# A change to a kernel

A Trainium2 kernel in Tile. Each change is traced through the code before it is run; then its result is given, and at the end why.

## The inputs

From the reference program:

~~~python
D_MODEL = 1024
BATCH = 1
SEQ = 256
DEPTH = 2
N_MIXERS = 2
HEAD_DIM = 64
N_HEADS = D_MODEL // HEAD_DIM
N_RWKV = (DEPTH + 1) // 2
N_MOBA = DEPTH // 2
DECAY_LORA = max(32, int(round(1.8 * D_MODEL ** 0.5 / 32)) * 32)
AAA_LORA = max(32, int(round(1.8 * D_MODEL ** 0.5 / 32)) * 32)
GATE_LORA = max(32, int(round(0.6 * D_MODEL ** 0.8 / 32)) * 32)
GN_EPS = HEAD_DIM * 1e-5
MOBA_BLOCK = 256
MOBA_TOPK = 3
Q_CHUNK = 128
ROPE_THETA = 10000.0
D_FF = -(-8 * D_MODEL // (3 * 256)) * 256
ALPHA = (2 * DEPTH) ** 0.25
BETA = (8 * DEPTH) ** -0.25
LN_EPS = 1e-5
kernel_name = 'rwkv7_moba_deepnorm_hybrid'
_drawn_inputs = setup_inputs
def setup_inputs(seed: int = 0) -> dict:
    key = jax.random.key(seed)
    ks = iter(jax.random.split(key, 32))
    C, H, N, F = D_MODEL, N_HEADS, HEAD_DIM, D_FF
    nrm = lambda shape, s: jax.random.normal(next(ks), shape, jnp.float32) * s
    return {
        'x': nrm((BATCH, SEQ, C), 1.0),
        'rwkv_mu': jax.random.uniform(next(ks), (N_RWKV, 6, C), jnp.float32),
        'rwkv_w_rkv': nrm((N_RWKV, 3, C, C), C ** -0.5),
        'rwkv_w0': jax.random.uniform(next(ks), (N_RWKV, C), jnp.float32, -5.0, 0.5),
        'rwkv_w1': nrm((N_RWKV, C, DECAY_LORA), C ** -0.5),
        'rwkv_w2': nrm((N_RWKV, DECAY_LORA, C), 0.5 * DECAY_LORA ** -0.5),
        'rwkv_a0': nrm((N_RWKV, C), 0.1),
        'rwkv_a1': nrm((N_RWKV, C, AAA_LORA), C ** -0.5),
        'rwkv_a2': nrm((N_RWKV, AAA_LORA, C), 0.5 * AAA_LORA ** -0.5),
        'rwkv_g1': nrm((N_RWKV, C, GATE_LORA), C ** -0.5),
        'rwkv_g2': nrm((N_RWKV, GATE_LORA, C), GATE_LORA ** -0.5),
        'rwkv_k_k': 0.85 + nrm((N_RWKV, C), 0.05),
        'rwkv_k_a': 1.0 + nrm((N_RWKV, C), 0.05),
        'rwkv_r_k': nrm((N_RWKV, H, N), 0.1),
        'rwkv_gn_g': 1.0 + nrm((N_RWKV, C), 0.05),
        'rwkv_gn_b': nrm((N_RWKV, C), 0.02),
        'rwkv_w_o': nrm((N_RWKV, C, C), BETA * C ** -0.5),
        'moba_w_qkv': nrm((N_MOBA, C, 3 * C), C ** -0.5),
        'moba_w_o': nrm((N_MOBA, C, C), BETA * C ** -0.5),
        'ffn_w_in': nrm((DEPTH, C, 2 * F), C ** -0.5),
        'ffn_w_down': nrm((DEPTH, F, C), BETA * F ** -0.5),
        'ln_mix_g': 1.0 + nrm((DEPTH, C), 0.05),
        'ln_mix_b': nrm((DEPTH, C), 0.02),
        'ln_ffn_g': 1.0 + nrm((DEPTH, C), 0.05),
        'ln_ffn_b': nrm((DEPTH, C), 0.02),
    }
def setup_inputs(seed=0):
    import zlib
    import numpy as np
    out = dict(_drawn_inputs(seed))
    spreads = {}
    factors = {'rwkv_w1': 8.0,
     'rwkv_w2': 8.0,
     'rwkv_a0': 6.288,
     'rwkv_k_k': 8.0,
     'rwkv_k_a': 5.326,
     'rwkv_gn_g': 6.049,
     'rwkv_gn_b': 8.0}
    for name, (base, spread) in spreads.items():
        noise = np.random.default_rng([zlib.crc32(name.encode()), seed]).standard_normal(out[name].shape)
        drawn = base * np.exp(spread * noise) if base else spread * noise
        out[name] = __import__('jax').numpy.asarray(drawn.astype(out[name].dtype))
    for name, factor in factors.items():
        out[name] = (out[name] * factor).astype(out[name].dtype)
    return out
~~~

## The kernel

This version passes the check below. Parts that the changes do not touch are left out, as marked.

~~~python
import math
from contextlib import ExitStack
import concourse.bass as bass
import concourse.tile as tile
from concourse import mybir
from concourse._compat import with_exitstack
F32 = mybir.dt.float32
F32R = mybir.dt.float32r
AF = mybir.ActivationFunctionType
ALU = mybir.AluOpType
AX = mybir.AxisListType
PSUM = bass.MemoryType.PSUM
D = 1024
T = 256
H = 16
HD = 64
KT = D // 128
FF = 2816
NJ = FF // 128
C = 64
NC = T // C
ALPHA = 4.0 ** 0.25
LN_EPS = 1e-5
GN_EPS = HD * 1e-5
DEC = math.exp(-0.5)
SCALE = HD ** -0.5
HALF = (slice(0, 64), slice(64, 128))
TOK = (slice(0, 128), slice(128, 256))
NSLOT = 25
RAW, SPL = 3, 4
FIRST = 2
TAIL = 4
AHEAD = 0.2
INFLIGHT = 3
TICK, WARM = 10.24 / 3, 3060
MARGIN = 0.9
FILLS = (2, 2, 2, 2, 1, 1, 1, 1)
FILLI = (0, 0, 0, 0)
FREE = 8
LAG = 2
KPS = 4
W2AT = 1
SELAT = 5
SPLITR = True
LATE = 0.93
FENCE = True
GQ = -1
GW = "T"
HELD = 0
RING = True
CUTS = (tuple(slice(*x) for x in ((0, 512), (512, 1024))), tuple(slice(*x) for x in ((0, 512), (512, 1024))),
        tuple(slice(*x) for x in ((512, 1024), (0, 512))))
OFF = ('ka', 'kb1', 'xxv')
MIXR = 'dve'
MIXA = "dve"
BON = 'pool'
BONW = 'g'
ORDERED = False
PL = {'wo0': [0, 1, 2, 3, 4, 5, 6, 7, 8, 9, 10, 11], 'qkv': [0, 1, 2, 3, 4, 5, 6, 7], 'wo1': [4, 5, 6, 7], 'v': [0, 1, 2, 3, 4, 5, 6, 7], 'in1': [2, 3]}
LD = {}
MIXV = 'dve'
MIXG = 'pool'
def LEADS(specs):
    res, n = {}, {}
    for i, x in enumerate(specs):
        k = n[x[0]] = n.get(x[0], -1) + 1
        if x[0] in LD:
            a, b, c = LD[x[0]]
            if a <= k < b:
                res[i] = c
    return res
def POOLED(specs):
    res, n = set(), {}
    for i, x in enumerate(specs):
        k = n[x[0]] = n.get(x[0], -1) + 1
        if k in PL.get(x[0], ()):
            res.add(i)
    return res
MU, W0, A0, KK, KA, RK, GNG, GNB = 0, 48, 56, 64, 72, 80, 88, 96
ORDER = mybir.DependencyInfo(mybir.DependencyClass.NoSync, mybir.DependencyReason.DATA)
class Stream:
    def __init__(self, engines, wp, slot, specs, I, gates):
        self.sync, self.act, self.dve, self.pool = engines
        self.pooled, self.hold = POOLED(specs), {}
        self.lead = LEADS(specs)
        self.wp, self.slot, self.specs, self.I, self.gates = wp, slot, specs, I, gates
        self.nl = self.nu = 0
        self.raw, self.sp, self.freed, self.done, self.ring = {}, {}, {}, {}, []
        self.split = [Event() for _ in specs]
        self.used = [Event() for _ in range(len(specs) + 1)]
    def load(self, upto):
        while self.nl < len(self.specs) and (self.nl < upto or self.specs[self.nl][1] == "native"):
# ... lines 93 to 96 left out
            else:
                raw = self.wp.tile([128, 1024], F32, tag="raw", name=f"raw{i}", bufs=RAW)
# ... lines 99 to 106 left out
    def run(self):
        for i, (name, kind, a, b, rows, src) in enumerate(self.specs):
# ... lines 109 to 115 left out
            if kind in ("native", "raw"):
                self.sp[i] = r
                self.I.reach(self.split[i], r)
                continue
            hl = []
            for t in ("hi", "lo")[:1 if kind in ("stack", "cast") else 2]:
                if kind in ("keep", "cast"):
                    x = self.slot([1024], f"{t}{i}", F32R)
                else:
                    x = self.wp.tile([128, 1024], F32R, tag=t, name=f"{t}{i}", bufs=SPL)
# ... lines 126 to 133 left out
            if kind in ("stack", "cast"):
                (self.pool.tensor_copy if kind == "cast" else self.act.copy)(out=hl[0], in_=r)
                yield hl[0]
                x = slice(rows // 3 * 2, rows)
                if kind == "stack":
                    (self.pool if i in self.pooled else self.dve).tensor_tensor(hl[0][x], r[x], hl[0][x].bitcast(F32), ALU.subtract)
                self.freed[i] = self.I.clk.ready(hl[0])
                self.sp[i] = hl
                self.I.reach(self.split[i], hl[0])
                continue
            n = 2 if name == "wo0" else 1
            c = b // n
            for j in range(n):
                self.act.copy(out=hl[0][:, :, j * c:(j + 1) * c], in_=r[:, :, j * c:(j + 1) * c])
                yield hl[0][:, :, j * c:(j + 1) * c]
                (self.pool if i in self.pooled else self.dve).tensor_tensor(hl[1][:, :, j * c:(j + 1) * c], r[:, :, j * c:(j + 1) * c],
                                       hl[0][:, :, j * c:(j + 1) * c].bitcast(F32), ALU.subtract)
            self.freed[i] = self.I.clk.ready(hl[1])
            self.sp[i] = hl
            self.I.reach(self.split[i], hl[1])
    def get(self, name):
        n = self.nu
        assert self.specs[n][0] == name, (self.specs[n][0], name)
        self.nu += 1
        self.I.reach(self.used[n])
        self.done[n - 1] = self.I.clk.free.get("PE", 0.0)
        self.freed.setdefault(n - 1, self.done[n - 1])
        yield self.split[n]
        return self.sp.pop(n)
TABLES = {AF.Sigmoid: ("sigmoid",), AF.Tanh: ("sigmoid", "exp", "silu"), AF.Exp: ("exp",), AF.Sqrt: ("sqrt",),
          AF.Silu: ("silu",)}
class Clock:
    def __init__(self):
        self.free, self.written, self.floor = {"DMA": 0.0, "ACT": 0.6, "POOL": 0.6}, {}, 0.0
        self.queue = 0.584
        self.table, self.ordered = None, ORDERED
        self.columns = {}
    @staticmethod
    def region(x):
        pitch, n = x.ap[0]
        p0, lo = divmod(x.offset, pitch)
        dims = sorted(((st, m) for st, m in x.ap[1:] if m > 1), reverse=True)
        span = [1 + sum((m - 1) * st for st, m in dims[i:]) for i in range(2)]
        period = dims[0][0] if dims and span[1] < dims[0][0] else 0
        return x.name, (p0, p0 + n, lo, lo + span[0], period, lo % period if period else 0, span[1])
    @staticmethod
    def meets(a, b):
        if a[0] >= b[1] or b[0] >= a[1] or a[2] >= b[3] or b[2] >= a[3]:
            return False
        if a[4] and a[4] == b[4]:
            d = (b[5] - a[5]) % a[4]
            return d < a[6] or a[4] - d < b[6]
        return True
    def ready(self, *aps):
        t = 0.0
        for x in aps:
            name, r = self.region(x)
            t = max([t] + [w for q, w in self.written.get(name, ()) if self.meets(q, r)])
        return t
    def write(self, x, t):
        name, r = self.region(x)
        old = [q for q in self.written.get(name, ()) if not (r[0] <= q[0][0] and q[0][1] <= r[1] and r[2] <= q[0][2]
                                                             and q[0][3] <= r[3] and not r[4])]
        self.written[name] = [q for q in old if q[0] != r] + [(r, t)]
    def low(self, t):
        tick = int(t / TICK)
        return self.columns.get(tick, 0.0) < MARGIN * WARM * (t / TICK - tick)
# ... lines 201 to 248 left out
class Engine:
    def __init__(self, tc, eng, name, clk):
        self.tc, self.eng, self.name, self.clk, self.last, self.held = tc, eng, name, clk, None, None
    def __getattr__(self, op):
        f = getattr(self.eng, op)
        def call(*args, **kw):
            ins = f(*args, **kw).ins
            self.clk.charge(self.name, op, args, kw)
            if op != "dma_start":
                held = self.last if self.clk.ordered else self.held
                if held is not None:
                    self.tc.add_manual_dep(ins, held.name, ORDER, reason="order of issue")
                self.last = ins
        return call
    def fence(self):
        if FENCE:
            self.held = self.last
class Event:
    def __init__(self):
        self.t = None
class Issue:
    def __init__(self, clk):
        self.clk, self.now, self.parts, self.n = clk, 0.0, [], 0
    def add(self, rank, gen, thin=False):
        self.parts.append([rank, self.n, 0.0, gen, self.clk.floor, thin])
        self.n += 1
    def reach(self, ev, *aps):
        ev.t = max(self.now, self.clk.ready(*aps))
    def idle(self, eng):
        return lambda: self.clk.free.get(eng, 0.0) - AHEAD
    def after(self, aps, fn, *args, rank=0):
        def part():
            yield aps
            fn(*args)
        self.add(rank, part())
    def when(self, y):
        if isinstance(y, Event):
            return y.t
        if callable(y):
            return y()
        if isinstance(y, (int, float)):
            return y
        return self.clk.ready(*(y if isinstance(y, (tuple, list)) else (y,)))
# ... lines 292 to 304 left out
def weight_specs(a):
    specs = []
    def s1(name, key, idx, kind="split", cols=128):
        specs.append((name, kind, KT, cols, 128, a[key][idx]))
    def s2(name, key, cb, kind="split"):
        for q in range(4):
            specs.append((name, kind, 2, 512, 128, a[key][cb * 4 + q]))
    def ffn(i):
        for n in range(2 * FIRST):
            specs.append((f"in{i}", "split", 4, 256, 128, a[f"w_if{i}"][n]))
        for j in range(FIRST, NJ):
            for u in range(2):
                s1(f"in{i}", f"w_in{i}", (j - FIRST) * 2 + u)
            if LAG <= j < NJ - TAIL + LAG:
                specs.append((f"down{i}", "split", 1, 1024, 128, a[f"w_dn{i}"][j - LAG]))
        for j in range(NJ - TAIL, NJ):
            specs.append((f"down{i}", "keep", 1, 1024, 128, a[f"w_dn{i}"][j]))
    for p in range(KT):
# ... lines 323 to 348 left out
def trunk(ctx, tc, a, out):
# ... lines 350 to 352 left out
    pe, sync = Engine(tc, nc.tensor, "PE", clk), Engine(tc, nc.sync, "SP", clk)
    const = ctx.enter_context(tc.tile_pool(name="const", bufs=1))
    wp = ctx.enter_context(tc.tile_pool(name="wp", bufs=2))
    sm = ctx.enter_context(tc.tile_pool(name="sm", bufs=2))
    tp = ctx.enter_context(tc.tile_pool(name="tp", bufs=NSLOT))
    pp = ctx.enter_context(tc.tile_pool(name="pp", bufs=8, space=PSUM))
    l0 = ctx.enter_context(ExitStack())
    early = ctx.enter_context(ExitStack())
    ep = early.enter_context(tc.tile_pool(name="ep", bufs=8))
    uid = [0]
    def nm(s):
        uid[0] += 1
        return f"{s}{uid[0]}"
    def bank(name):
        return pp.tile([128, 512], F32, tag="ps", name=nm(name))
    def slot(shape, name, dtype=F32):
        return tp.tile([128] + shape, dtype, tag="t4", name=nm(name))
    def early_slot(shape, name, dtype=F32):
        return ep.tile([128] + shape, dtype, tag="e4", name=nm(name))
    def half_slot(name, dtype=F32):
        return sm.tile([128, 2, T], dtype, tag="w2", name=nm(name), bufs=6)
    I = Issue(clk)
    E = {}
    def ev(name):
        return E.setdefault(name, Event())
    W = Stream((sync, act, dve, pool), wp, slot, weight_specs(a), I, {"wo0": ev(GW), **({"qkv": ev(f"hs0{NJ - 1 - GQ}")} if GQ >= 0 else {})})
    for i in range(2):
        at = [n for n, x in enumerate(W.specs) if x[0] == f"in{i}"][0]
        nxt = [n for n in range(at + 2 * FIRST, len(W.specs)) if W.specs[n][1] == "split"]
        for n in range(2 * FIRST):
            W.hold[nxt[n]] = ev(f"held{i}{n}")
    def mm(ps, lhsT, rhs, start, stop, **kw):
        pe.matmul(ps, lhsT, rhs, start=start, stop=stop, **kw)
    def tr(ps, src):
        pe.transpose(ps, src, ident)
    def table(fn, after):
        t = sm.tile([128, 1], F32, tag="tbl", name=nm("tbl"))
        act.activation(t, after, fn, bias=eps_ln, scale=0.0)
    eps_ln = const.tile([128, 1], F32, name="eps_ln")
    pool.memset(eps_ln, LN_EPS)
    eps_gn = const.tile([128, 1], F32, name="eps_gn")
    pool.memset(eps_gn, GN_EPS)
    table(AF.Sigmoid, eps_ln)
    vec = const.tile([128, 104], F32, name="vec")
# ... lines 397 to 408 left out
    cst = const.tile([128, 514], F32, name="cst")
# ... lines 410 to 413 left out
    ommu = const.tile([128, 48], F32, name="ommu")
    dve.tensor_scalar(ommu, vec[:, 0:48], -1.0, 1.0, ALU.mult, ALU.add)
    omka = const.tile([128, 8], F32, name="omka")
    dve.tensor_scalar(omka, vec[:, KA:KA + 8], -1.0, 1.0, ALU.mult, ALU.add)
    selrk = const.tile([128, KT, 2], F32, name="selrk")
    def pieces(new=slot):
        return [(new([4, T], "xhi", F32R), new([4, T], "xlo", F32R)) for _ in range(2)]
    def split(hi, lo, src, done=None, eng=dve):
        yield src
        act.copy(out=hi, in_=src)
        yield hi
        eng.tensor_tensor(lo, src, hi.bitcast(F32), ALU.subtract)
        if done is not None:
            done()
    def count(n, fn):
        left = [n]
        def call():
            left[0] -= 1
            if left[0] == 0:
                fn()
        return call
    def c4(x):
        return x.rearrange("p a (c t) -> p a c t", c=NC)
    def on(name):
        return pool if name in OFF else dve
    def a2(ps):
        return ps.rearrange("p (a t) -> p a t", a=2)
    def mm_s1(ps, w, xs, name=None):
        n = 0
        for k in range(KT):
            if name is not None and k % 2 == 0:
                yield ev(f"{name}{k // 2}")
            xh, xl = xs[k // 4]
            for ww, xx in ((w[0], xh), (w[1], xh), (w[0], xl)):
                mm(ps, ww[:, k, :], xx[:, k % 4, :], start=(n == 0), stop=(n == 3 * KT - 1))
                n += 1
            if k % 4 == 3:
                yield 0.0
    def mm_s2(ps, w, xs, k0, half, first, last):
        n = 0
        for kk in range(2):
            xh, xl = xs[(k0 + kk) // 4]
            k = (k0 + kk) % 4
            for ww, xx in ((w[0], xh), (w[1], xh), (w[0], xl)):
                mm(ps, xx[:, k, TOK[half]], ww[:, kk, :], start=(first and n == 0), stop=(last and n == 5))
                n += 1
    def load_gb(g_, b_):
        res = []
        for src in (g_, b_):
            t = slot([D], "gb")
            act.dma_start(t, bass.AP(tensor=src.tensor, offset=src.offset, ap=[[0, 128], [1, D]]))
            res.append(t)
        return res
    def turn(src, q, name):
        ps = bank(name)
        for k in range(4):
            tr(ps[:, k * 128:(k + 1) * 128], src[:, (q * 4 + k) * 128:(q * 4 + k + 1) * 128])
        return ps.rearrange("p (k t) -> p k t", k=4)
    def layer_norm(hps, x, gb, cuts, done):
        g, b = gb
        st = sm.tile([128, 3, 6], F32, tag="lnst", name=nm("lnst"))
# ... lines 475 to 479 left out
        mv = sm.tile([128, 2], F32, tag="lnmv", name=nm("lnmv"))
        dve.bn_aggr(mv, st[:, :len(cuts), :])
        rs = sm.tile([128, 1], F32, tag="lnrs", name=nm("lnrs"))
# ... lines 483 to 487 left out
        for cb in range(2):
            sl = slice(cb * 512, cb * 512 + 512)
            if cb == 1:
                dve.scalar_tensor_tensor(x[:, sl], x[:, sl], mv[:, 0:1], g[:, sl], ALU.subtract, ALU.mult)
# ... lines 492 to 494 left out
    def norm_and_turn(ev_in, hps, x, gb, xs, half, done, cuts):
        yield ev_in
        fin = count(2, lambda: I.reach(done, xs[0][1][:, :, TOK[half]], xs[1][1][:, :, TOK[half]]))
        def turned(q):
            def part():
                yield x[:, q * 512:(q + 1) * 512]
                v = turn(x, q, "tr")
                I.add(1, split(xs[q][0][:, :, TOK[half]], xs[q][1][:, :, TOK[half]], v, done=fin))
            I.add(1, part())
        yield from layer_norm(hps, x, gb, cuts, turned)
    mixed = {}
    xx = [slot([4, T], "xx") for _ in range(2)]
    def shifts():
        for u in range(4):
            q, o = u // 2, (u % 2) * 2
            yield xT[q][:, o:o + 2, :]
            pool.tensor_tensor(xx[q][:, o:o + 2, :], xT[q][:, o:o + 2, 0:T], xT[q][:, o:o + 2, 1:T + 1], ALU.subtract)
    raws = {}
    def mix(rank, name, n, new=None, first=False, eng=dve):
        xs = mixed[name] = pieces(new) if new is not None else [slot([4, T], "mix") for _ in range(2)]
        left = count(4, lambda: I.reach(ev(name), *(p for x in xs for p in (x if new is not None else (x,)))))
        def fin(u):
            I.reach(ev(f"{name}{u}"), *(x[:, (u % 2) * 2:(u % 2) * 2 + 2, :] for x in (xs[u // 2] if new is not None else xs[u // 2:u // 2 + 1])))
            left()
# ... lines 519 to 548 left out
        for u in range(4):
            I.add(rank, part(u))
    av, Ev = [slot([4, T], "a") for _ in range(2)], [slot([4, T], "E") for _ in range(2)]
    G, Gi = [slot([4, NC, C + 1], "G") for _ in range(2)], Ev
    GC = const.tile([128, KT, NC], F32, name="GC")
    def lora():
# ... lines 555 to 562 left out
        for k in range(KT):
            mm(ps, w1a1[:, k, :], xT[k // 4][:, k % 4, 1:T + 1], start=(k == 0), stop=False)
        yield mw
        for k in range(KT):
            mm(ps, mw[:, k, :], xx[k // 4][:, k % 4, :], start=False, stop=(k == KT - 1))
        I.add(1, gate(0, ps))
        I.add(1, gate(1, ps))
    def gate(n, ps):
        hr = sm.tile([128, T], F32R, tag="lr", name=nm("lr"))
        yield ps
        if n == 0:
            src = sm.tile([128, T], F32, tag="lf", name=nm("lf"), bufs=1)
            for h in HALF:
                act.activation(src[h], ps[:64], AF.Tanh)
            yield src
            act.copy(out=hr, in_=src)
        else:
            src = ps
            for h in HALF:
                act.copy(out=hr[h], in_=ps[64:])
        yield hr
        dve.tensor_tensor(hr[64:], src[64:], hr[64:].bitcast(F32), ALU.subtract)
        lst, col, done = ((Ev, W0, "w"), (av, A0, "a"))[n]
        def sigmoid(u, ps):
            for j in range(2):
                p = u * 2 + j
                act.activation(lst[p // 4][:, p % 4, :], ps[:, j * T:(j + 1) * T], AF.Sigmoid,
                               bias=vec[:, col + p:col + p + 1], scale=1.0)
            if u % 2 == 1:
                I.reach(ev(f"{done}{u // 2}"), lst[u // 2])
# ... lines 593 to 595 left out
        for u in range(4):
            zp = bank("z")
            for j in range(2):
                p = u * 2 + j
                zj, cols = zp[:, j * T:(j + 1) * T], slice(p * 128, (p + 1) * 128)
                mm(zj, hi[:, cols], hr, True, False)
                mm(zj, lo[:64, cols], hr[:64], False, True)
            I.after(zp, sigmoid, u, zp)
            yield 0.0
    def decays(g):
# ... lines 606 to 619 left out
    AR = [slot([2, NC, 2, C], "AR") for _ in range(4)]
    nsq, ksrc = [], {}
    def norms(u):
# ... lines 623 to 632 left out
        for hf in range(2):
            for j in range(2):
                h = hf * 16 + (u * 2 + j) * 2
                mm(nsq[0][:, h:h + 2], sq[:, j, TOK[hf]], sel2, True, True)
        I.reach(ev(f"ss{u}"), nsq[0])
    rn = const.tile([128, 32], F32, name="rn")
    rnT = const.tile([48, T], F32R, name="rnT")
    def rnorms():
# ... lines 641 to 652 left out
        yield ps[:16, :T]
        act.copy(out=rnT[:16], in_=ps[:16, :T])
        yield rnT[:16]
        dve.tensor_tensor(rnT[32:], ps[:16, :T], rnT[:16].bitcast(F32), ALU.subtract)
        I.reach(ev("rn"), rnT)
    def weigh(u):
# ... lines 659 to 667 left out
        for j, x in enumerate(ksrc[u]):
            js = slice(0, 2) if len(ksrc[u]) == 1 else j
            dve.tensor_tensor(kg[g][:, o:o + 2, :][:, js], x, w[:, js], ALU.mult)
        I.reach(ev(f"ka{u}"), kg[g][:, o:o + 2, :])
        yield ev(f"G{g}")
        yield I.idle("DVE")
        for hp in range(2):
            r = HALF[hp]
            on(f"kb{hp}").tensor_tensor(KB[u][r, :, :, hp, :], c4(kg[g][r, o:o + 2, :]), c4(Gi[g][r, o:o + 2, :]), ALU.mult)
        yield I.idle("DVE")
        on("av").tensor_tensor(av[g][:, o:o + 2, :], av[g][:, o:o + 2, :], Gi[g][:, o:o + 2, :], ALU.mult)
        I.reach(ev(f"kd{u}"), KB[u], av[g][:, o:o + 2, :])
    SC = SCh = None
    BKt = [slot([2, 2, NC, C], "BKt") for _ in range(4)]
    KB = [slot([2, NC, 2, C], "KB") for _ in range(4)]
    sb = const.tile([128, 2, 16], F32, name="sb")
    rk = {}
    def keys(q):
# ... lines 686 to 688 left out
        for j in range(2):
            mm(rb[:, j * T:(j + 1) * T], lora2[2][0][:, q * 2 + j, :], rnT, True, True)
        kk = kkr[g][:, o:o + 2, :]
        yield rb
        dve.tensor_tensor(kk, kk, a2(rb), ALU.mult)
        yield ev(f"G{g}")
        for j in range(2):
            dve.scalar_tensor_tensor(AR[q][:, j, :, 0, :], kkr[g][:, o + j, :].rearrange("p (c t) -> p c t", c=NC),
                                     -1.0, G[g][:, o + j, :, 0:C], ALU.mult, ALU.mult)
        yield ev(f"kd{q}")
        for hp in range(2):
            r = HALF[hp]
            on(f"kk{hp}").tensor_tensor(KB[q][r, :, :, 1 - hp, :], c4(kkr[g][r, o:o + 2, :]), c4(av[g][r, o:o + 2, :]), ALU.mult)
        I.reach(ev(f"kb{q}"), KB[q], AR[q][:, :, :, 0, :])
    def receptance(q, ps):
        g, o = q // 2, (q % 2) * 2
        yield ps
        yield ev(f"G{g}")
        r = a2(ps)
        dve.tensor_tensor(AR[q][:, :, :, 1, :], c4(r), G[g][:, o:o + 2, :, 1:C + 1], ALU.mult)
        I.reach(ev(f"ar{q}"), AR[q][:, :, :, 1, :])
        yield ev(f"ka{q}")
        yield I.idle("DVE")
        rk[q] = half_slot("rk")
        dve.tensor_tensor(rk[q], r, kg[g][:, o:o + 2, :], ALU.mult)
        I.reach(ev(f"rk{q}"), rk[q])
    def scores(q):
        yield ev(f"kb{q}")
        yield ev(f"ar{q}")
        yield ev("SC")
        fin = count(4, lambda: I.reach(ev(f"sc{q}"), SC[:, :, q * 2:q * 2 + 2]))
        def done(j, hp, ps):
            dve.tensor_tensor(SC[:, hp, q * 2 + j], ps.rearrange("p (c t) -> p c t", c=NC),
                              mask[:, None, :].to_broadcast([128, NC, 128]), ALU.mult)
            fin()
        for j in range(2):
            for hp in range(2):
                rs = HALF[hp]
                ps = bank("sc")
                for c in range(NC):
                    mm(ps[:, c * 128:(c + 1) * 128], KB[q][rs, j, c].rearrange("p o t -> p (o t)"),
                       AR[q][rs, j, c].rearrange("p o t -> p (o t)"), True, True)
                I.after(ps, done, j, hp, ps)
                yield 0.0
    def transposed(q):
        yield ev(f"sc{q}")
        def done(j, ps):
            act.copy(out=BKt[q][:, j].rearrange("p a c t -> p c a t"), in_=ps.rearrange("p (c a t) -> p c a t", c=NC, a=2))
        for j in range(2):
            ps = bank("bkt")
            for c in range(NC):
                tr(ps[:, c * 128:(c + 1) * 128], KB[q][:, j, c].rearrange("p o t -> p (o t)"))
            I.after(ps, done, j, ps)
            yield 0.0
    def bonus_sums():
        ps = bank("bonus")
        for q in range(4):
            yield ev(f"rk{q}")
            for hf in range(2):
                for j in range(2):
                    p = q * 2 + j
                    mm(ps[:, hf * 16 + p * 2:hf * 16 + p * 2 + 2], rk[q][:, j, TOK[hf]], selrk[:, p, :], True, True)
        yield ps[:, :32]
        act.copy(out=sb, in_=ps[:, :32].rearrange("p (a h) -> p a h", a=2))
        I.reach(ev("sb"), sb)
    def blk(hp, d, d2):
        r = 64 * (1 - hp) + 32 * d
        return SCh[r:r + 32, hp, :, 32 * d2:32 * d2 + 32]
    def inverse():
        LT, TT, TN = slot([32, 32], "LT"), slot([32, 32], "TT"), slot([32, 32], "TN")
        tmp = sm.tile([128, 256], F32, tag="tmp", name="tmp", bufs=1)
# ... lines 760 to 784 left out
        for hp in range(2):
            I.add(4, merge(hp, TN, nps, tps), True)
        for hp in range(2):
            r = 64 * (1 - hp)
            dve.transpose(TN[r:r + 32].rearrange("t h s -> t s h"), TT[32 * hp:32 * hp + 32])
            I.reach(ev(f"TN{hp}"), TN[r:r + 32])
            yield I.idle("DVE")
        for d in (1, 0):
            for hp in range(2):
                q = 2 * d + hp
                dve.transpose(blk(hp, d, d).rearrange("s h t -> s t h"),
                              TT[32 * q:32 * q + 32].rearrange("p s t -> p t s"))
                I.reach(ev(f"back{d}{hp}"), blk(hp, d, d))
                yield I.idle("DVE")
    ready = count(4, lambda: I.reach(ev("T"), SC))
    def merge(hp, TN, nps, tps):
        r = 64 * (1 - hp)
        lo, hi = slice(r, r + 32), slice(r + 32, r + 64)
        parts = [(q, slice(q * 16, q * 16 + 16)) for q in range(2)]
        yield ev(f"TN{hp}")
        for q, hs in parts:
            for i in range(16):
                mm(nps[q][hi, i * 32:(i + 1) * 32], blk(hp, 0, 1)[:, q * 16 + i, :], TN[lo, q * 16 + i, :], True, True)
            I.after(nps[q][hi], lambda q, hs: act.copy(out=TN[hi, hs, :], in_=nps[q][hi].rearrange("p (h s) -> p h s", h=16)), q, hs)
        yield from fill(FILLI[hp])
        yield ev(f"back1{hp}")
        def done(q, hs):
            act.copy(out=blk(hp, 0, 1)[:, hs, :], in_=tps[q][lo].rearrange("p (h s) -> p h s", h=16))
            ready()
        for q, hs in parts:
            yield TN[hi, hs, :]
            for i in range(16):
                mm(tps[q][lo, i * 32:(i + 1) * 32], TN[hi, q * 16 + i, :], blk(hp, 1, 1)[:, q * 16 + i, :], True, True)
            I.after(tps[q][lo], done, q, hs)
        yield from fill(FILLI[2 + hp])
    vt = [slot([D], "v") for _ in range(2)]
    UV = [slot([2, KT, HD], "UV") for _ in range(NC)]
    yt = [slot([H, HD], "y") for _ in range(2)]
    filled = [0]
    def fill(n=1):
        for _ in range(n):
            k = filled[0]
            if k == 16 - FREE:
                return
            filled[0] += 1
            I.reach(ev(f"go{k}"))
            yield ev(f"fill{k}")
    def recurrence():
        S, zs, sp, fins = [None, None], [None, None], [None, None], {}
        group = [(f, i, f * 4 + i, slice(i * 64, (i + 1) * 64)) for f in range(2) for i in range(4)]
        def each(f):
            for i in range(4):
                for hp in range(2):
                    yield i, f * 4 + i, slice(i * 64, (i + 1) * 64), hp, HALF[hp], HALF[1 - hp]
        def z_done(f, z):
            zs[f] = sm.tile([128, 4, HD], F32, tag="zs", name=nm("zs"))
            act.copy(out=zs[f], in_=z[:, :256].rearrange("p (h d) -> p h d", h=4))
            I.reach(ev(f"zs{f}"), zs[f])
        def step_z(f, c):
            if c > 0:
                yield S[f]
            z = bank("z")
            for i, p, ds, hp, vr, ur in each(f):
                mm(z[ur, ds], SC[vr, hp, p, c, 0:64], UV[c][vr, hp, p, :], start=True, stop=(c == 0))
                if c > 0:
                    mm(z[ur, ds], AR[p // 2][vr, p % 2, c, 0, :], S[f][vr, i, :], start=False, stop=True)
            E[f"zs{f}"] = Event()
            I.after(z[:, :256], z_done, f, z)
        def u_done(f, c, u):
            for hp, cp in ((0, dve.tensor_copy), (1, act.copy)):
                ur = HALF[1 - hp]
                cp(out=UV[c][ur, hp, f * 4:f * 4 + 4, :], in_=u[ur, :256].rearrange("p (h d) -> p h d", h=4))
            I.reach(ev(f"u{f}"), UV[c][:, :, f * 4:f * 4 + 4, :])
        def step_u(f, c):
            yield ev(f"zs{f}")
            u = bank("u")
            for i, p, ds, hp, vr, ur in each(f):
                mm(u[ur, ds], SC[ur, hp, p, c, 0:64], zs[f][ur, i, :], True, True)
            E[f"u{f}"] = Event()
            I.after(u[:, :256], u_done, f, c, u)
        def s_done(f, c, s):
            Sn = sm.tile([128, 4, HD], F32, tag=f"S{f}", name=nm("S"))
            sv = s[:, :256].rearrange("p (a d) -> p a d", a=4)
            gc = GC[:, f * 4:f * 4 + 4, c:c + 1].to_broadcast([128, 4, HD])
            if c == 0:
                dve.tensor_tensor(Sn, sv, gc, ALU.mult)
            else:
                dve.tensor_tensor(Sn, sv, S[f], ALU.add)
                dve.tensor_tensor(Sn, Sn, gc, ALU.mult)
            S[f] = Sn
            I.reach(ev(f"S{f}"), Sn)
        def step_s(f, c):
            yield ev(f"u{f}")
            s = bank("s")
            for i, p, ds, hp, vr, ur in each(f):
                mm(s[vr, ds], BKt[p // 2][:, p % 2, hp, c, :], UV[c][:, hp, p, :], True, True)
            E[f"S{f}"] = Event()
            I.after(s[:, :256], s_done, f, c, s)
        def y_done(f, c, y):
            y3 = yt[c // 2].rearrange("p (h a) d -> p a h d", a=2)
            for hp in range(2):
                act.copy(out=y3[HALF[c % 2], hp, f * 4:f * 4 + 4], in_=y[HALF[hp], :256].rearrange("p (h d) -> p h d", h=4))
            fins[f, c // 2]()
        def step_y(f, c, Sc):
            yield ev(f"u{f}")
            if c % 2 == 0:
                fins[f, c // 2] = count(2, lambda: I.reach(ev(f"y{c // 2}{f}"), yt[c // 2]))
            y = bank("y")
            for i, p, ds, hp, vr, ur in each(f):
                if c > 0:
                    mm(y[vr, ds], AR[p // 2][vr, p % 2, c, 1, :], Sc[vr, i, :], start=True, stop=False)
                mm(y[vr, ds], SC[:, hp, p, c, 64:128], UV[c][:, hp, p, :], start=(c == 0), stop=True)
            I.after(y[:, :256], y_done, f, c, y, rank=1)
        yield ev("T")
        for hp in range(2):
            yield ev(f"back0{hp}")
        old = [None, None]
        for c in range(NC):
            for f in range(2):
                g, e = 1 - f, c - 1 + f
                if c > 0:
                    yield ev(f"S{f}")
                old_f = S[f]
                yield from fill((8 if c < 2 else 16) - FREE - filled[0])
                yield ev(f"v{f}{c // 2}")
                yield from step_z(f, c)
                if 0 <= e < NC - 1:
                    yield from step_s(g, e)
                yield from fill(FILLS[2 * c + f])
                yield from step_u(f, c)
                if e >= 0:
                    yield from step_y(g, e, old[g])
                old[f] = old_f
        yield from step_y(1, NC - 1, old[1])
    gT, Q = [slot([4, T], "gT") for _ in range(2)], [slot([4, T], "Q") for _ in range(2)]
    def bonus():
        yield ev("sb")
        yield ev(BONW)
        for hf in range(2):
            for f in range(2):
                yield ev(f"v{f}{hf}")
            v3 = vt[hf].rearrange("p (h d) -> p h d", h=H)
            for f in range(2):
                hs = slice(f * 8, f * 8 + 8)
                beng = dict(pool=pool, dve=dve)[BON]
                if BON == "dve":
                    yield I.idle("DVE")
                beng.tensor_tensor(v3[:, hs], v3[:, hs], sb[:, hf, hs, None].to_broadcast([128, 8, HD]), ALU.mult)
            yield ev("g")
            for q in range(2):
                yield vt[hf][:, q * 512:(q + 1) * 512]
                v = turn(vt[hf], q, "bo")
                yield v
                yield I.idle("DVE")
                for k in range(4):
                    i = GNB + q * 4 + k
                    dve.scalar_tensor_tensor(Q[q][:, k, TOK[hf]], v[:, k, :], vec[:, i:i + 1], gT[q][:, k, TOK[hf]],
                                             ALU.add, ALU.mult)
                yield Q[q][:, :, TOK[hf]]
                gs, i = gT[q][:, :, TOK[hf]], GNG + q * 4
                pool.tensor_tensor(gs, gs, vec[:, i:i + 4, None].to_broadcast([128, 4, 128]), ALU.mult)
                I.reach(ev(f"Q{hf}{q}"), Q[q][:, :, TOK[hf]], gs)
    xs0 = pieces()
    def group_norm(hf, f):
        st = sm.tile([128, 8, 6], F32, tag="gst", name=nm("gst"))
        mv = sm.tile([128, 8, 2], F32, tag="gmv", name=nm("gmv"))
        rs = sm.tile([128, 8], F32, tag="grs", name=nm("grs"))
        y = yt[hf][:, f * 8:f * 8 + 8, :]
        yield ev(f"y{hf}{f}")
        for h0 in range(0, 8, 4):
            yield I.idle("DVE")
            for h in range(h0, h0 + 4):
                dve.bn_stats(st[:, h, :], y[:, h, :])
            for h in range(h0, h0 + 4):
                dve.bn_aggr(mv[:, h, :], st[:, h, :])
        yield mv
        act.activation(rs, mv[:, :, 1], AF.Sqrt, bias=eps_gn, scale=1.0)
        dve.tensor_tensor(y, y, mv[:, :, 0:1].to_broadcast([128, 8, HD]), ALU.subtract)
        yield rs
        dve.reciprocal(rs, rs)
        dve.tensor_tensor(y, y, rs[:, :, None].to_broadcast([128, 8, HD]), ALU.mult)
        yield y
        yield ev(f"Q{hf}{f}")
        v = turn(yt[hf].rearrange("p h d -> p (h d)"), f, "yt")
        yield v
        m = sm.tile([128, 4, 128], F32, tag="w2", name=nm("yg"), bufs=6)
# ... lines 971 to 975 left out
    def k_done(u, ps):
# ... lines 977 to 982 left out
        if u < KPS:
            if u > 0:
                act.copy(out=kg[g][:, o:o + 2, :], in_=ps)
            else:
                for j in range(2):
                    act.copy(out=kg[g][:, o + j, :], in_=ps[j])
            ksrc[u] = [kg[g][:, o:o + 2, :]]
        else:
            ksrc[u] = [ps] if u > 0 else ps
        I.reach(ev(f"k{u}"), *ksrc[u])
    def v_part(ps, w, hf, q, kks=(0, 1)):
        for kk in kks:
            k = q * 2 + kk
            xh, xl = mixed["xv"][k // 4]
            for n, (ww, xx) in enumerate(((w[0], xh), (w[1], xh), (w[0], xl))):
                mm(ps, xx[:, k % 4, TOK[hf]], ww[:, kk, :], start=(k + n == 0), stop=(k + n == KT + 1))
    def v_done(hf, cb, ps):
        act.copy(out=vt[hf][:, cb * 512:(cb + 1) * 512], in_=ps)
        for c in (2 * hf, 2 * hf + 1):
            for hp in range(2):
                act.copy(out=UV[c][HALF[hp], hp, cb * 4:cb * 4 + 4],
                         in_=ps[HALF[c % 2], :].rearrange("p (h a d) -> p a h d", a=2, d=HD)[:, hp])
        I.reach(ev(f"v{cb}{hf}"), vt[hf][:, cb * 512:(cb + 1) * 512],
                *(x[:, :, cb * 4:cb * 4 + 4] for x in UV[2 * hf:2 * hf + 2]))
    hgs = slot([3, T], "hg", F32R)
    def gates(n, rows, ps):
        yield ps[:rows, :T]
        x = half_slot("sg")[:rows, 0, :]
        act.activation(x, ps[:rows, :T], AF.Sigmoid)
        yield x
        act.copy(out=hgs[:rows, n * 2, :], in_=x)
        yield hgs[:rows, n * 2, :]
        if n == 0:
            dve.tensor_tensor(hgs[:, 1, :], x, hgs[:, 0, :].bitcast(F32), ALU.subtract)
        else:
            dve.tensor_tensor(hgs[32:64, 2, :], x[32:64], hgs[32:64, 2, :].bitcast(F32), ALU.subtract)
        I.reach(ev(f"hg{n}"), hgs[:rows, n:n * 2 + 1, :] if n else hgs[:, 0:2, :])
    def g_done(u, ps):
        act.copy(out=gT[u // 2][:, (u % 2) * 2:(u % 2) * 2 + 2, :], in_=a2(ps))
        if u == 3:
            I.reach(ev("g"), *gT)
    def dense0():
        nonlocal SC, SCh
        for u in range(4):
            if u == 0:
# ... lines 1028 to 1031 left out
                for n in range(4):
                    yield ev(f"mx{n}")
                    for j in range(2):
                        for k in range(2):
                            mm(ps[j], w[j][:, n * 2 + k, :], raws[n][:, k, :], start=(n + k == 0), stop=(n + k == 4))
                        yield 0.0
            else:
                ps = a2(bank("k"))
                for j in range(2):
                    w = yield from W.get("k")
                    yield from mm_s1(ps[:, j, :], w, mixed["xk"], "xk")
            I.after(ps, k_done, u, ps)
            for at, name, ns in ((W2AT, "w2", (0, 1)), (SELAT, "sel", (2,))):
                if u == at // 2:
# ... lines 1046 to 1058 left out
        scp = l0.enter_context(tc.tile_pool(name="scp", bufs=1))
        SC = scp.tile([128, 2, KT, NC, 128], F32, name="SC")
        SCh = SC.rearrange("p a h c t -> p a (h c) t")
        I.reach(ev("SC"))
        yield ev("xv")
        mix(3, "xg", 5, eng=dict(pool=pool, dve=dve)[MIXG])
# ... lines 1065 to 1070 left out
        for hf in range(2):
            I.after(ps[hf], v_done, hf, 0, ps[hf])
        yield ev("xg")
        for n, rows in enumerate((128, 96)):
            w = yield from W.get("g1")
            ps = bank("g1")
            for k in range(KT):
                mm(ps[:rows, :T], w[:, k, :], mixed["xg"][k // 4][:, k % 4, :], start=(k == 0), stop=(k == KT - 1))
            I.add(1, gates(n, rows, ps))
            yield 0.0
# ... lines 1081 to 1084 left out
        for u in range(4):
            ps = bank("g")
            for j in range(2):
                p = u * 2 + j
                for n, (ww, xx_) in enumerate(((g2[0][0], hgs[:, 0, :]), (g2[0][1], hgs[:, 0, :]), (g2[0][0], hgs[:, 1, :]),
                                               (g2[1][0], hgs[:96, 2, :]))):
                    mm(ps[:, j * T:(j + 1) * T], ww[:, 0, p * 128:(p + 1) * 128], xx_, start=(n == 0), stop=(n == 3))
                yield 0.0
            I.after(ps, g_done, u, ps)
        ws = []
        for _ in range(4):
            ws.append((yield from W.get("v")))
        n = 0
        for hf in range(2):
            ps = bank("v")
            for q in range(4):
                for kk in range(2):
# ... lines 1102 to 1107 left out
                    yield 0.0
            I.after(ps, v_done, hf, 1, ps)
        yield ev("xy00")
        xtok = [slot([D], "xtok") for _ in range(2)]
# ... lines 1112 to 1135 left out
    def ffn(i, xs, evs, finish):
        hs, acc = {}, [[None] * 2 for _ in range(2)]
        fp = pools["fp"]
        def hidden(j, ps):
            yield ps
            sg = fp.tile([128, T], F32, tag="silu", name=nm("silu"))
# ... lines 1142 to 1144 left out
            hh, hl = (fp.tile([128, T], F32R, tag=t, name=nm(t), bufs=max(TAIL, LAG + 1) + 1) for t in ("hh", "hl"))
# ... lines 1146 to 1148 left out
            if j == NJ - 1:
                act.fence()
                dve.fence()
                table(AF.Sqrt, hh.bitcast(F32)[:, 0:1])
        def down(j, w, hf, cuts=(slice(0, 512), slice(512, 1024))):
            hh, hl = hs[j]
            n = 0
            for ww, xx in ((w[0], hh), (w[1], hh), (w[0], hl)):
                for sl in cuts:
                    c0 = sl.start % 512
                    mm(acc[hf][sl.start // 512][:, c0:c0 + sl.stop - sl.start], xx[:, TOK[hf]], ww[:, 0, sl],
                       start=(j == 0 and n == 0), stop=(j == NJ - 1 and n == 2))
                n += 1
# ... lines 1162 to 1164 left out
        def hidden_half(hf, ps):
            v = ps.rearrange("p (j u c) -> p u j c", u=2, c=128)
            yield ps
            sg = sm.tile([128, FIRST, 128], F32, tag="w2", name=nm("sg"), bufs=6)
# ... lines 1169 to 1181 left out
        for hf in range(2):
            ps = bank("gn")[:, :FIRST * 256]
            for n in range(2 * FIRST):
# ... lines 1185 to 1190 left out
                for k in range(4):
                    xh, xl = xs[q]
                    for ww, xx in ((ws[n][0], xh), (ws[n][1], xh), (ws[n][0], xl)):
                        mm(ps[:, j * 256:(j + 1) * 256], xx[:, k, TOK[hf]], ww[:, k, :],
                           start=(q + m == 0), stop=(q == 1 and m == 11))
                        m += 1
# ... lines 1197 to 1200 left out
        for j in range(FIRST, NJ):
# ... lines 1202 to 1206 left out
            if j == FIRST:
                for hf in range(2):
                    for cb in range(2):
                        acc[hf][cb] = bank("acc")
            if LAG <= j < NJ - TAIL + LAG:
                w = yield from W.get(f"down{i}")
                yield ev(f"hs{i}{j - LAG}")
                for hf in range(2):
                    down(j - LAG, w, hf)
        ws = []
        for _ in range(TAIL):
            ws.append((yield from W.get(f"down{i}")))
        for hf in range(2):
            for sl in CUTS[0]:
                for n in range(TAIL):
                    yield ev(f"hs{i}{NJ - TAIL + n}")
                    down(NJ - TAIL + n, ws[n], hf, (sl,))
            finish(hf, acc[hf])
    att = {}
    def rope(ps, dst, hf, done):
# ... lines 1227 to 1229 left out
        m = fp.tile([128, 2, 8, HD], F32, tag="ro", name=nm("ro"))
        dve.tensor_tensor(m[:, 0], v, att["cos"][:, hf, None, :].to_broadcast([128, 8, HD]), ALU.mult)
        for s in range(2):
            dve.tensor_tensor(m[:, 1, :, s * 32:(s + 1) * 32], v[:, :, (1 - s) * 32:(2 - s) * 32],
# ... lines 1234 to 1238 left out
        yield t
        act.copy(out=dst[:, :, TOK[hf]], in_=t)
        I.reach(done, dst[:, :, TOK[hf]])
    def head(h):
        fp = pools["fp"]
        p, hp = h // 2, h % 2
        g, o, rs = p // 4, p % 4, HALF[hp]
        for n in ("q0", "q1", "k0", "k1"):
            yield ev(f"{n}{g}")
# ... lines 1248 to 1251 left out
        qT, kT = att["q"][g], att["k"][g]
        mm(ps[:, 0:128], qT[rs, o, 0:128], kT[rs, o, 0:128], True, True)
        mm(ps[:, 128:384], qT[rs, o, 128:256], kT[rs, o, :], True, True)
        yield ps[:, :384]
        s = fp.tile([128, 384], F32, tag="sc", name=nm("sc"), bufs=4)
        dve.scalar_tensor_tensor(s, ps[:, :384], SCALE, att["causal"], ALU.mult, ALU.add)
        mx = sm.tile([128, 2], F32, tag="nmx", name=nm("nmx"), bufs=4)
        sums = sm.tile([128, 2], F32, tag="sums", name=nm("sums"), bufs=4)
        parts = ((0, slice(0, 128)), (1, slice(128, 384)))
        for i, sl in parts:
            dve.tensor_reduce(mx[:, i:i + 1], s[:, sl], AX.X, ALU.max, negate=True)
# ... lines 1263 to 1276 left out
        pt = fp.tile([128, 384], F32, tag="pt", name=nm("pt"), bufs=4)
        act.copy(out=pt, in_=tp_[:, :384])
        yield pt
        if hp == 0:
# ... lines 1281 to 1283 left out
        po, va = att[p], att["v"]
        mm(po[rs, 0:256], va[0][:, h * 64:(h + 1) * 64], pt[:, 0:256], start=True, stop=False, skip_group_check=True)
        mm(po[rs, 128:256], va[1][:, h * 64:(h + 1) * 64], pt[:, 256:384], start=False, stop=True,
           skip_group_check=True)
        I.reach(ev(f"pv{h}"))
        I.reach(ev(f"head{h}"))
# ... lines 1290 to 1293 left out
    def dense1(xs, xtok):
        fp = pools["fp"]
        cs1 = fp.tile([128, 640], F32, tag="cs1", name="cs1", bufs=1)
# ... lines 1297 to 1306 left out
        def va_done(cb, ps, hf):
            act.copy(out=va[hf][:, cb * 512:(cb + 1) * 512], in_=ps)
            if hf == 1:
                I.reach(ev(f"va{cb}"), *(x[:, cb * 512:(cb + 1) * 512] for x in va))
        def qkv_done(cb, ps, hf):
            if cb >= 4:
                I.after(ps, va_done, cb - 4, ps, hf)
            else:
                n = "qk"[cb // 2]
                I.add(1, rope(ps, att[n][cb % 2], hf, ev(f"{n}{hf}{cb % 2}")))
# ... lines 1317 to 1339 left out
        def out_part(hf, q, cb):
            mm_s2(res[hf][cb], ws[q, cb], ats, q * 2, hf, q == 0, q == 3)
# ... lines 1342 to 1360 left out
    def dense():
        xs, xtok = yield from dense0()
        clk.ordered = False
        l0.close()
        pools["fp"] = ctx.enter_context(tc.tile_pool(name="fp", bufs=2))
        gb = load_gb(a["ln_ffn_g"][0], a["ln_ffn_b"][0])
        xn = pieces()
        def finish0(hf, ps):
            I.add(1, norm_and_turn(ev(f"f0{hf}"), ps, xtok[hf], gb, xn, hf, ev(f"x2{hf}"), CUTS[0]))
            I.reach(ev(f"f0{hf}"), *ps)
# ... lines 1371 to 1373 left out
        def last(hf, ps):
            def store(cb):
                for n in range(2):
                    sl = slice(cb * 512 + n * 256, cb * 512 + n * 256 + 256)
                    (sync, act)[n].dma_start(out[0, TOK[hf], sl], xtok[hf][:, sl])
            yield from layer_norm(ps, xtok[hf], gb1, CUTS[0], store)
        yield from ffn(1, xs, [ev("x30"), ev("x31")], lambda hf, ps: I.add(1, last(hf, ps)))
    def start():
        mix(0, "xk", 2, early_slot, True)
        yield from shifts()
        I.reach(ev("xx"), *xx)
        mix(2, "xr", 0, early_slot, eng=dict(pool=pool, dve=dve)[MIXR])
        yield ev("xr")
        for p in range(KT):
            pool.tensor_scalar(selrk[:, p, :], sel2, vec[:, RK + p:RK + p + 1], None, ALU.mult)
# ... lines 1389 to 1410 left out
_INS = ['x', 'rwkv_mu', 'rwkv_w_rkv', 'rwkv_w0', 'rwkv_w1', 'rwkv_w2', 'rwkv_a0', 'rwkv_a1', 'rwkv_a2',
# ... lines 1412 to 1433 left out
def _layout(inp):
    import numpy as np
    def s1(w, n=128):
        return w.reshape(KT, 128, w.shape[1] // n, n).transpose(2, 1, 0, 3).reshape(w.shape[1] // n, 128, KT * n)
    def s2(w):
        return w.reshape(4, 2, 128, w.shape[1] // 512, 512).transpose(3, 0, 2, 1, 4).reshape(-1, 128, 1024)
# ... lines 1440 to 1448 left out
    d["w_g1a"], d["w_g1b"] = s1(inp["rwkv_g1"][0][:, :128]), s1(np.tile(inp["rwkv_g1"][0][:, 128:], (1, 3)), 96)
    d["w_g2a"], d["w_g2b"] = inp["rwkv_g2"][0][:128], np.tile(inp["rwkv_g2"][0][128:], (3, 1))
# ... lines 1451 to 1460 left out
def _arrays(inputs):
    import numpy as np
    d = _layout({n: np.asarray(inputs[n]) for n in _INS})
    d.update(_constants())
    return {n: np.ascontiguousarray(v) for n, v in d.items()}
def kernel(**inputs):
# ... lines 1467 to 1470 left out
    for n, v in _arrays(inputs).items():
        arrays[f"in_{n}_dram"] = v
        aps[n] = nc.dram_tensor(f"in_{n}_dram", v.shape, mybir.dt.from_np(v.dtype), kind="ExternalInput").ap()
    o = nc.dram_tensor("out_0_dram", (1, T, D), F32, kind="ExternalOutput").ap()
# ... lines 1475 to 1479 left out
~~~

## The check

Each version is built for the chip and then run in the instruction-level simulator with its race detector on. The run must end, and the outputs must be finite and agree with the reference within bounds. A version can fail by a data race, a semaphore race, a deadlock, NaN or inf, wrong values, a read of memory that it has not written, or a refusal by the build. The simulator fills memory that was never written with NaN and refuses most reads of bytes that still belong to an earlier tile. Tile gives a tile its slot at its first write; tiles of one tag take their slots in the order in which the code first writes them, while other ready work may be reordered; a deadlock over slots is found when the kernel is built.

## Change 1, to the kernel above

~~~diff
--- before.py
+++ after.py
@@ -26,10 +26,10 @@
 SCALE = HD ** -0.5
 HALF = (slice(0, 64), slice(64, 128))
 TOK = (slice(0, 128), slice(128, 256))
-NSLOT = 25
+NSLOT = 24
 RAW, SPL = 3, 4
 FIRST = 2
-TAIL = 4
+TAIL = 5
 AHEAD = 0.2
 INFLIGHT = 3
 TICK, WARM = 10.24 / 3, 3060
@@ -830,26 +830,27 @@
             I.reach(ev(f"go{k}"))
             yield ev(f"fill{k}")
     def recurrence():
-        S, zs, sp, fins = [None, None], [None, None], [None, None], {}
-        group = [(f, i, f * 4 + i, slice(i * 64, (i + 1) * 64)) for f in range(2) for i in range(4)]
+        S, zs, fins, zy = [None, None], [None, None], {}, {}
         def each(f):
             for i in range(4):
                 for hp in range(2):
                     yield i, f * 4 + i, slice(i * 64, (i + 1) * 64), hp, HALF[hp], HALF[1 - hp]
         def z_done(f, z):
             zs[f] = sm.tile([128, 4, HD], F32, tag="zs", name=nm("zs"))
-            act.copy(out=zs[f], in_=z[:, :256].rearrange("p (h d) -> p h d", h=4))
+            for hp, cp in ((0, act.copy), (1, dve.tensor_copy)):
+                cp(out=zs[f][HALF[1 - hp]], in_=z[:, hp])
             I.reach(ev(f"zs{f}"), zs[f])
         def step_z(f, c):
             if c > 0:
                 yield S[f]
-            z = bank("z")
+            zy[f, c] = z = bank("z").rearrange("p (a h d) -> p a h d", a=2, d=HD)
             for i, p, ds, hp, vr, ur in each(f):
-                mm(z[ur, ds], SC[vr, hp, p, c, 0:64], UV[c][vr, hp, p, :], start=True, stop=(c == 0))
                 if c > 0:
-                    mm(z[ur, ds], AR[p // 2][vr, p % 2, c, 0, :], S[f][vr, i, :], start=False, stop=True)
+                    mm(z[:, hp, i, :], AR[p // 2][vr, p % 2, c].rearrange("p a t -> p (a t)"), S[f][vr, i, :], start=True, stop=False,
+                       skip_group_check=True)
+                mm(z[HALF[0], hp, i, :], SC[vr, hp, p, c, 0:64], UV[c][vr, hp, p, :], start=(c == 0), stop=True, skip_group_check=True)
             E[f"zs{f}"] = Event()
-            I.after(z[:, :256], z_done, f, z)
+            I.after(z[HALF[0]], z_done, f, z[HALF[0]])
         def u_done(f, c, u):
             for hp, cp in ((0, dve.tensor_copy), (1, act.copy)):
                 ur = HALF[1 - hp]
@@ -882,29 +883,24 @@
             I.after(s[:, :256], s_done, f, c, s)
         def y_done(f, c, y):
             y3 = yt[c // 2].rearrange("p (h a) d -> p a h d", a=2)
-            for hp in range(2):
-                act.copy(out=y3[HALF[c % 2], hp, f * 4:f * 4 + 4], in_=y[HALF[hp], :256].rearrange("p (h d) -> p h d", h=4))
+            act.copy(out=y3[HALF[c % 2], :, f * 4:f * 4 + 4], in_=y)
             fins[f, c // 2]()
-        def step_y(f, c, Sc):
+        def step_y(f, c):
             yield ev(f"u{f}")
             if c % 2 == 0:
                 fins[f, c // 2] = count(2, lambda: I.reach(ev(f"y{c // 2}{f}"), yt[c // 2]))
-            y = bank("y")
+            y = zy[f, c][HALF[1]]
             for i, p, ds, hp, vr, ur in each(f):
-                if c > 0:
-                    mm(y[vr, ds], AR[p // 2][vr, p % 2, c, 1, :], Sc[vr, i, :], start=True, stop=False)
-                mm(y[vr, ds], SC[:, hp, p, c, 64:128], UV[c][:, hp, p, :], start=(c == 0), stop=True)
-            I.after(y[:, :256], y_done, f, c, y, rank=1)
+                mm(y[:, hp, i, :], SC[:, hp, p, c, 64:128], UV[c][:, hp, p, :], start=(c == 0), stop=True, skip_group_check=True)
+            I.after(y, y_done, f, c, y, rank=1)
         yield ev("T")
         for hp in range(2):
             yield ev(f"back0{hp}")
-        old = [None, None]
         for c in range(NC):
             for f in range(2):
                 g, e = 1 - f, c - 1 + f
                 if c > 0:
                     yield ev(f"S{f}")
-                old_f = S[f]
                 yield from fill((8 if c < 2 else 16) - FREE - filled[0])
                 yield ev(f"v{f}{c // 2}")
                 yield from step_z(f, c)
@@ -913,9 +909,8 @@
                 yield from fill(FILLS[2 * c + f])
                 yield from step_u(f, c)
                 if e >= 0:
-                    yield from step_y(g, e, old[g])
-                old[f] = old_f
-        yield from step_y(1, NC - 1, old[1])
+                    yield from step_y(g, e)
+        yield from step_y(1, NC - 1)
     gT, Q = [slot([4, T], "gT") for _ in range(2)], [slot([4, T], "Q") for _ in range(2)]
     def bonus():
         yield ev("sb")
~~~

### Trace

1. The hunks in order.
- `NSLOT` 25 to 24: `bufs` of pool `tp`, tag `t4`.
- `TAIL` 4 to 5: one more `keep` spec per ffn (hi and lo in `t4`); `hh`/`hl` in `fp` go from `bufs` 5 to 6.
- `recurrence`: `sp` and `group` dropped, `zy` added.
- `z_done`: two copies, ScalarE and VectorE, out of `z[HALF[0]]` into halves of `zs`.
- `step_z`: the bank is viewed as `[128, 2, 4, 64]`. A 128-column matmul with `start=True` comes first for c > 0, then the `SC` matmul on partitions 0-63.
- `y_done`: one copy in place of two.
- `step_y`: `bank("y")` and the `AR[..., 1, :]` matmul go; output goes to `zy[f, c][HALF[1]]` with `start=(c == 0)`.
- Loop: `old` removed.

2. Layout of the new bank. With a=2 and d=64, 512 columns give h=4. `z[:, hp, i, :]` starts at column hp·256 + i·64, so i=3, hp=1 covers 448-511: exactly one 2 KiB bank. `AR[q]` is `[128, 2, NC, 2, C]`, so `AR[p // 2][vr, p % 2, c]` flattens to 64 partitions × 128 columns. Output partitions 0-63 receive `AR[..., 0, :]ᵀ·S` (the old z term) and partitions 64-127 receive `AR[..., 1, :]ᵀ·S` (the old y term). `S[f]` at `step_z(f, c)` is the value that `old_f = S[f]` captured, so the y seed uses the right state.

3. The rule for the flags. The Trainium skill, "PSUM — Partial Sum Buffer", states that a matmul with `first_mm` clears the written-bits of the whole 2 KiB bank on each 32-partition quadrant it writes and leaves data alone. A matmul without it adds where the bit is set and overwrites where it is clear. It also states that matmuls start and complete in program order, and warns that one group clearing another's bits gives wrong numbers with no error.

4. Trips with c = 0 (f=0, then f=1). `step_z` issues eight matmuls on partitions 0-63, each `start=True, stop=True`; each overwrites its 64 columns and the data of earlier ones stays. `step_y(f, 0)` does the same on partitions 64-127 with `start=True`. All 512 columns are written in both halves before `z_done` and `y_done` read them, so chunk 0 comes out right.

5. `step_z(0, 1)`, the z half. Is a z sum broken by a later `start`? For (i=0, hp=0) the `AR` matmul clears quadrants 0-3 and sets columns 0-63; the `SC` matmul with `start=False` adds on partitions 0-63. For (0, 1) the clear comes again, columns 256-319 are set and the add follows. In written order each pair is adjacent and closed before the next clear, so the z values are complete.

6. The y half of the same bank. Do the seeds keep their bits until `step_y`? Each of the eight `start=True` matmuls writes 128 partitions, so each clears quadrants 2 and 3 over the whole bank. Bits set on partitions 64-127 after each one:
- (0,0): columns 0-63.
- (0,1): columns 256-319 only.
- (1,0): columns 64-127 only.
- (3,1), the last: columns 448-511 only.

7. `step_y(0, 1)` runs in trip (c=1, f=1), where e = 1 and g = 0. Its matmuls `mm(y[:, hp, i, :], SC[:, hp, p, c, 64:128], UV[c][:, hp, p, :], start=(c == 0), ...)` have `start=False`. They need `UV[c][ur]`, written by `u_done` from `zs[f]`, which `z_done` fills from all four i per hp, so all eight clears precede them. Columns 0-447 have clear bits and are overwritten, losing the `r·S` term; only columns 448-511 accumulate. Seven of eight heads per group lose the state term. The same holds for (1,1), (0,2), (1,2), (0,3) and the closing `step_y(1, NC - 1)`: tokens 64-255 in 14 of 16 heads. A different order of the pairs changes which head survives, not the count. The values are finite, since every column is written.

8. The copies. `z_done` for hp=0 reads `z[0:64, 0]` into `zs[64:128]` on ScalarE; for hp=1 VectorE reads `z[0:64, 1]` into `zs[0:64]`. `step_u` reads `zs[f][ur]` with ur = `HALF[1 - hp]`, which matches. Shapes are `[64, 4, 64]` on both sides, and both engines may read PSUM with one PSUM input. Both now read quadrants 0-1 of one bank, a pairing the PSUM page counts as a collision if concurrent. Both accesses are on one pool tile, and Tile serialises same-bank pairs of two engines within a tile. `y_done` copies `[64, 2, 4, 64]` into `y3[HALF[c % 2], :, f*4:f*4+4]`, the same shape, with a = hp.

9. TensorE neighbours. hp=0 reads operands from partitions 0-63 and hp=1 from 64-127: different row tiles. Before, they wrote `z[ur]`, opposite halves of the bank. Now (i,0) and (i,1) both write quadrants 0-1 (and 2-3 for c > 0) of one bank back to back, from c = 0 on. The PSUM page states that two writes from different row tiles of one tiling mode into one bank × quadrant raise a collision, and Tile gives two TensorE instructions queue order only. No line adds a wait. This is a real hazard, met at `step_z(0, 0)`, earlier than step 7; whether the race detector or the builder flags it is not shown in the printed lines.

10. PSUM slots. The z bank now lives until `y_done`, one trip longer, while `bank("y")` is gone. In trip (1,1) the recurrence's live tiles are z(0,1), z(1,1), s and u, plus z(1,0) if its copy is pending: five of 8, beside the fill banks, whose lines are partly left out, and those of `bonus`. No slot cycle appears in the printed code.

11. `TAIL` = 5. Spec and use agree: `LAG <= j < 19` gives `down` 0-16 in both `weight_specs` and `ffn`, and the keeps cover 17-21. Ten `t4` slots hold keeps instead of eight, out of 24; `xtok` (2), `gb` (2), `xs` (4) and `xn` (4) bring that to 22. `hh` 17-21 are live together, five of six. The peak in layer 0 against 24 slots depends on lines left out. Space: `tp` shrinks by one slot, `fp` grows by 2 × 1024 bytes per partition, a net fall.

12. Weighing. The overwritten seeds of step 7 occur on every schedule and follow from printed lines, and the simulator follows the written-bits; removing the inter-chunk term from 14 heads over three quarters of the tokens should exceed the bounds. The row-tile bank conflict of step 9 would be met earlier if it is reported, and a slot deadlock from `NSLOT` = 24 would be met at build, but neither is established by the printed code. The forecast is finite but wrong values, with the bank conflict second.

Verdict before the run: it gives wrong values (chance of passing: 5 in 100).

### Result

The version failed with a data race.

~~~text
PsumBankConflict: PSUM bank conflict (core 0): PE WRITE(z176_1588) and the earlier PE WRITE(z176_1588) both use PSUM bank 2, partitions 0-31, and nothing orders them: the earlier instruction is PE instruction #778 and engine PE is only synchronized with PE instructions through #730. PSUM collision: two Tensor Engine matmuls from different row tiles (stationary operands at SBUF partitions 0 and 64, tiling mode 64x64) write the same PSUM bank quadrant (partitions 0-63 and 0-63) without ordering. The PE array runs different row tiles of one tiling mode concurrently; on trn2 this is NRT error 1004 (PSUM_COLLISION) at 4 or more fp32 columns per matmul and silently wrong sums at 1-2 columns.
Prior Instruction I-1589 :  PE Matmult out=[dt.float32@z176_1588_set:[[512, 64], [1, 64]]] in=[dt.float32@UV33_136_set:[[1024, 64], [1, 64]], dt.float32@SC_939_set:[[8192, 64], [1, 64]]] start_tensor_calc=True stop_tensor_calc=True tile_size=(64, 64) tile_position=(0, 0) 
Current Instruction I-1590 :  PE Matmult out=[dt.float32@z176_1588_set+256:[[512, 64], [1, 64]]] in=[dt.float32@UV33_136_set+66048:[[1024, 64], [1, 64]], dt.float32@SC_939_set+528384:[[8192, 64], [1, 64]]] start_tensor_calc=True stop_tensor_calc=True tile_size=(64, 64) tile_position=(64, 0) 
~~~

## Trying a fix

Step 9 found it: I-1589 and I-1590 are the (0,0) and (0,1) `SC` matmuls of `step_z(0, 0)`, on `z176_1588` partitions 0-63. The repair below orders the two row tiles within one bank; the repeated `start=True` of steps 6 and 7 needs mending too.

~~~diff
--- before.py
+++ after.py
@@ -836,20 +836,27 @@
                 for hp in range(2):
                     yield i, f * 4 + i, slice(i * 64, (i + 1) * 64), hp, HALF[hp], HALF[1 - hp]
-        def z_done(f, z):
-            zs[f] = sm.tile([128, 4, HD], F32, tag="zs", name=nm("zs"))
-            for hp, cp in ((0, act.copy), (1, dve.tensor_copy)):
-                cp(out=zs[f][HALF[1 - hp]], in_=z[:, hp])
-            I.reach(ev(f"zs{f}"), zs[f])
+        def z_done(f, hp, z):
+            if hp == 0:
+                zs[f] = sm.tile([128, 4, HD], F32, tag="zs", name=nm("zs"))
+            (act.copy, dve.tensor_copy)[hp](out=zs[f][HALF[1 - hp]], in_=z)
+            if hp == 1:
+                I.reach(ev(f"zs{f}"), zs[f])
         def step_z(f, c):
             if c > 0:
                 yield S[f]
             zy[f, c] = z = bank("z").rearrange("p (a h d) -> p a h d", a=2, d=HD)
-            for i, p, ds, hp, vr, ur in each(f):
-                if c > 0:
-                    mm(z[:, hp, i, :], AR[p // 2][vr, p % 2, c].rearrange("p a t -> p (a t)"), S[f][vr, i, :], start=True, stop=False,
-                       skip_group_check=True)
-                mm(z[HALF[0], hp, i, :], SC[vr, hp, p, c, 0:64], UV[c][vr, hp, p, :], start=(c == 0), stop=True, skip_group_check=True)
+            for side in range(2):
+                if side == 1:
+                    yield z[HALF[0], 0]
+                    z_done(f, 0, z[HALF[0], 0])
+                for i, p, ds, hp, vr, ur in each(f):
+                    if hp != side:
+                        continue
+                    if c > 0:
+                        mm(z[:, hp, i, :], AR[p // 2][vr, p % 2, c].rearrange("p a t -> p (a t)"), S[f][vr, i, :],
+                           start=(hp == 0 and i == 0), stop=False, skip_group_check=True)
+                    mm(z[HALF[0], hp, i, :], SC[vr, hp, p, c, 0:64], UV[c][vr, hp, p, :], start=(c == 0), stop=True, skip_group_check=True)
             E[f"zs{f}"] = Event()
-            I.after(z[HALF[0]], z_done, f, z[HALF[0]])
+            I.after(z[HALF[0], 1], z_done, f, 1, z[HALF[0], 1])
         def u_done(f, c, u):
             for hp, cp in ((0, dve.tensor_copy), (1, act.copy)):
~~~

The ScalarE copy of the hp=0 half now stands between the row tiles: it waits for the hp=0 matmuls, and the hp=1 matmuls wait for it, since Tile serialises two engines on one bank. With one `start=True` per bank for c > 0, every seed keeps its bits until `step_y`. No bank is added. The remaining risks are that Tile lets hp=1 pass the copy of other columns, or that the unseen numerical effect of other hunks shows; both look small. Chance of passing: 80 in 100.

The patched version passed the check.

The run confirms that the copy between the two row tiles orders them and that the outputs stay within bounds; the patched version was not run on a chip. It cures the fault and keeps one merged bank per `(f, c)`. It gives up an overlap: the hp=1 matmuls wait for the ScalarE copy of hp=0. The single `start=True` for c > 0 and the other hunks, `NSLOT` and `TAIL` among them, are not proven alone.

## Why change 1 failed

The rule comes from the Trainium skill, "PSUM — Partial Sum Buffer": two TensorE writes from different row tiles of one tiling mode into one bank × quadrant collide, even at disjoint columns, and queue order does not separate them. Before the change `z[ur, ds]` protected these lines: it sent hp=0 to partitions 64-127 and hp=1 to 0-63.

By that page a chip would be harmed too: 64 columns per matmul is above the 4 at which error 1004 was measured (not run).

The trace in hindsight. Step 9 found the pair, the rule and the place ("met at `step_z(0, 0)`, earlier than step 7"), then set it aside: "whether the race detector or the builder flags it is not shown in the printed lines". Step 12 made the error by calling the conflict not "established by the printed code". The code does establish it. At c = 0 the `if c > 0` matmul is skipped, so hp=0 and hp=1 are adjacent as written, with `vr` at 0 and 64 and both outputs on `HALF[0]` of one bank, and no line orders them. The run has its race detector on, and wrong values are judged only after the run ends.

Step 4's "chunk 0 comes out right" and step 5's "the z values are complete" are false as stated: they considered only the written-bits, and step 9 did not correct them. The loss of seeds that steps 6 and 7 trace follows from the code, but the first run stopped before it could show, and the patched version mended it together with the conflict.

To carry over. When a change moves the PSUM outputs of matmuls from different row tiles (here with operands that start at partitions 0 and 64), check that no two row tiles of one tiling mode write the same bank × quadrant unordered. Such a conflict, certain at the first trip, ranks above a wrong-value fault that shows only in the outputs.
